# A change to a kernel

A Trainium2 kernel in Tile. Each change is traced through the code before it is run; then its result is given, and at the end why.

## The inputs

From the reference program:

~~~python
D_MODEL = 1024
BATCH = 1
SEQ = 1024
DEPTH = 2
DEC_BATCH = 1
DEC_SEQ = 512
PAST_LEN = 128
N_EVEN = (DEPTH + 1) // 2
N_ODD = DEPTH // 2
BLOCK = 128
ROPE_THETA = 10000.0
EPS = 1e-6
HEAD_DIM = 64
CONV_CH = D_MODEL // 2
CONV_WIDTH = 31
SWA_HEADS = (D_MODEL // 2) // HEAD_DIM
SWA_KV_HEADS = 2
WINDOW = 128
DIFF_HEADS = (D_MODEL // 2) // (2 * HEAD_DIM)
DIFF_WIDTH = DIFF_HEADS * 2 * HEAD_DIM
SSM_INNER = D_MODEL // 2
SSM_HEAD_DIM = 64
SSM_HEADS = SSM_INNER // SSM_HEAD_DIM
SSM_GROUPS = 2
SSM_STATE = 128
SSM_CONV = 5
SSM_CHUNK = 128
SSM_CONV_DIM = SSM_INNER + 2 * SSM_GROUPS * SSM_STATE
EVEN_SPLITS = (2 * CONV_CH, CONV_CH, SWA_HEADS * HEAD_DIM, SWA_KV_HEADS * HEAD_DIM,
               SWA_KV_HEADS * HEAD_DIM, SWA_HEADS * HEAD_DIM)
ODD_SPLITS = (DIFF_WIDTH, DIFF_WIDTH, DIFF_WIDTH, DIFF_WIDTH,
              SSM_INNER, SSM_CONV_DIM, SSM_HEADS, SSM_HEADS)
IN_EVEN = sum(EVEN_SPLITS)
IN_ODD = sum(ODD_SPLITS)
F32 = jnp.float32
~~~

The reference program's inputs, by name, type and shape:

~~~text
x_prompt: float32 [1, 1024, 1024]
x_sample: float32 [1, 512, 1024]
norm_g: float32 [2, 1024]
w_in0: float32 [1, 1024, 2816]
conv_w: float32 [1, 31, 512]
conv_b: float32 [1, 512]
conv_ln_g: float32 [1, 512]
conv_ln_b: float32 [1, 512]
sink: float32 [1, 8]
w_out0: float32 [1, 1024, 1024]
w_in1: float32 [1, 1024, 3600]
lambda_q1: float32 [1, 64]
lambda_k1: float32 [1, 64]
lambda_q2: float32 [1, 64]
lambda_k2: float32 [1, 64]
diff_norm_g: float32 [1, 128]
ssm_conv_w: float32 [1, 5, 1024]
ssm_conv_b: float32 [1, 1024]
dt_bias_f: float32 [1, 8]
dt_bias_b: float32 [1, 8]
a_log_f: float32 [1, 8]
a_log_b: float32 [1, 8]
d_skip: float32 [1, 8]
ssm_norm_g: float32 [1, 512]
w_out1: float32 [1, 1024, 1024]
final_norm_g: float32 [1024]
~~~

## The kernel

This version passes the check below. Parts that the changes do not touch are left out, as marked.

~~~python
import math
from contextlib import ExitStack, nullcontext
import numpy as np
import concourse.bass as bass
import concourse.tile as tile
from concourse import mybir
from concourse._compat import with_exitstack
F32 = mybir.dt.float32
F32R = mybir.dt.float32r
AF = mybir.ActivationFunctionType
ALU = mybir.AluOpType
AX = mybir.AxisListType
PSUM = bass.MemoryType.PSUM
DRAM = bass.MemoryType.DRAM
P = 128
DM = 1024
KT = DM // P
CH = 512
EPS = 1e-6
BIG = -1e30
LAM_INIT = 0.8 - 0.6 * math.exp(-0.3 * 1)
PC_G0, PC_G1, PC_GF, PC_CB, PC_LG, PC_LB = 0, 8, 16, 24, 28, 32
PC_CW = 36
PC_SB = PC_CW + 124
PC_SW = PC_SB + 8
PC_DG = PC_SW + 40
PC_SG = PC_DG + 1
PC_DTB = PC_SG + 4
PC_AL = PC_DTB + 1
NPRM = PC_AL + 1
RW_SINK, RW_DS, RW_LAM = 0, 8, 16
NROW = 16 + 256
PHASES = {
    "A1": (dict(cs=2, a=2, xs=1, fir=3, y6=5), dict(pjx=4, msx=1)),
    "A2": (dict(raw=2, v2=1, k4=3, v4=1, ct=4, ss=1, m2=1, sq=1, pT=5, pr=10, q6=2), dict(pjx=1, s1=3, trx=1)),
    "B1a": (dict(ct=10, ss=1, sq=1, dt=3, m2=3, a=3, y6=2), dict(pjx=4, msx=1)),
    "B1z": (dict(zr=2, zw=8, vw=8), dict(pjx=5)),
    "B1b": (dict(rk=2, lk=4, cs=2, p4=4, x3=2, bc=2, xd=2, y=2, t=1, nx=4, pb=1, yc=2, zt=1), dict(sg=1, msx=2, trx=1)),
    "B2": (dict(k4=4, v2=2, v4=2, q6=2, raw=2, pr=4, m2=2, sq=1, pT=3, ss=1, ct=2), dict(s1=2, trx=1)),
    "O1": (dict(sq=4, ct=16, ss=1, fin=16), dict(pjx=5)),
}
SHARED = dict(wr=3, e2=4, bcs=1)
BANKS = dict(pj=1, tr=1, ms=1)
@with_exitstack
def trunk_kernel(ctx, tc, x_p, x_s, xt_p, xt_s, w0, w1, wz, wdt, wo0, wo1, prm_d, row_d, cos_d, sin_d, cst_d, dlt_d, y_p, y_s):
    nc = tc.nc
    V, S, G, T_ = nc.vector, nc.scalar, nc.gpsimd, nc.tensor
    dma = nc.sync.dma_start
    def pool(name, bufs, **kw):
        return ctx.enter_context(tc.tile_pool(name=name, bufs=bufs, **kw))
# ... lines 51 to 57 left out
    def nm(s):
        cnt[0] += 1
        return f"{s}_{cnt[0]}"
    ph = {}
    def phase(name):
        if "stack" in ph:
            ph["stack"].close()
        st = ExitStack()
        if name is not None:
            ph["sb"], ph["ps"] = PHASES[name]
            kw = {} if not ph.get("on") else {"reuse_waits": "tile"}
            ph["on"] = True
            ph["sbp"] = {t: st.enter_context(tc.tile_pool(name=f"s{name}_{t}", bufs=1, **kw)) for t in ph["sb"]}
            ph["psp"] = {t: st.enter_context(tc.tile_pool(name=f"p{name}_{t}", bufs=1, space=PSUM, **kw))
                         for t in ph["ps"]}
        ph["stack"] = st
    def sb(tag, shape, dt=F32):
        if tag in SHARED:
            return wp.tile(list(shape), dt, tag=tag, name=nm(tag), bufs=SHARED[tag])
        return ph["sbp"][tag].tile(list(shape), dt, tag=tag, name=nm(tag), bufs=ph["sb"][tag])
    def pm(tag, shape=(P, CH)):
        extra = ph["ps"].get(tag + "x", 0)
        if extra:
            n = ph[tag] = (ph.get(tag, -1) + 1) % (BANKS[tag] + extra)
            if n >= BANKS[tag]:
                tag += "x"
        if tag in BANKS:
            return pp.tile(list(shape), F32, tag=tag, name=nm(tag), bufs=BANKS[tag])
        return ph["psp"][tag].tile(list(shape), F32, tag=tag, name=nm(tag), bufs=ph["ps"][tag])
    def x16():
        return xp.tile([P, KT, CH], F32R, tag="x16", name=nm("x16"))
    def tiny(n, tag, bufs=3):
        return tp.tile([P, n], F32, tag=tag, name=nm(tag), bufs=bufs)
    def const(shape, name, src=None, dt=F32):
        t = cp.tile(list(shape), dt, tag=name, name=name)
        if src is not None:
            dma(out=t, in_=src)
        return t
    def dram(shape, name, dt=F32):
        return dp.tile(list(shape), dt, tag=name, name=name)
    PAIR = (P, 2, CH)
    QUAD = (P, 4, P)
    HEADS = (P, 8, 64)
    prm = const([P, NPRM], "prm")
    cst = const([P, 5, P], "cst")
    ident = cst[:, 0, :]
    m_le, m_gt, m_ge, m_lt = (cst[:, i, :] for i in (1, 2, 3, 4))
    ones = const([P, P], "ones")
    V.memset(ones, 1.0)
    mean_w = const([P, P], "mean_w")
    V.memset(mean_w, 1.0 / 512)
    mhalf = const([P, 12], "mhalf")
    V.memset(mhalf, -0.5)
    SQ = [(x_p, y_p, 0, 2), (x_s, y_s, 2, 1)]
    XT = [xt_p, xt_s]
    CHUNKS = [(0, 0), (0, 1), (1, 0)]
    def xin(g):
        s, c = CHUNKS[g]
        return SQ[s][0].rearrange("(k p) t -> p k t", p=P)[:, :, c * CH:(c + 1) * CH]
    def yout(g):
        s, c = CHUNKS[g]
        return SQ[s][1].rearrange("(k p) t -> p k t", p=P)[:, :, c * CH:(c + 1) * CH]
    def pos(g):
        c = CHUNKS[g][1]
        return slice(c * CH, (c + 1) * CH)
    def tok(g):
        return slice(g * CH, (g + 1) * CH)
    TT = 3 * CH
    NBT = TT // P
    R = NBT * 8
    x1d = dram([P, KT, TT], "x1d")
    x2d = dram([P, KT, TT], "x2d")
    catd = [dram([P, KT, TT], f"cat{i}d") for i in range(2)]
    qd = [dram([4, P, TT], f"q{i}d") for i in range(2)]
    kd = [dram([1 if i == 0 else 4, P, TT], f"k{i}d") for i in range(2)]
    vd = [dram([1 if i == 0 else 4, P, NBT, P], f"v{i}d") for i in range(2)]
    gd = [dram([P, 4, TT], f"g{i}d") for i in range(3)]
    xbd = dram([P, NBT, 768], "xbd")
    bcd = dram([P, 4, TT], "bcd")
# ... lines 137 to 140 left out
    def rstd_of(ssq, n, scale, eps=None):
        v = tiny(12, "v")
        if eps is None:
            V.tensor_scalar(out=v[:, 0:n], in0=ssq, scalar1=scale, scalar2=EPS, op0=ALU.mult, op1=ALU.add)
        else:
            V.scalar_tensor_tensor(out=v[:, 0:n], in0=ssq, scalar=scale, in1=eps, op0=ALU.mult, op1=ALU.add)
        r = tiny(12, "r")
        G.tensor_tensor(out=r[:, 0:n], in0=v[:, 0:n], in1=mhalf[:, 0:n], op=ALU.pow)
        return r
    def tok_sum(slabs, n=4, tag="ms"):
        acc = pm(tag, (P, 12))[:, 0:n]
        for t in range(n):
            for i, sl in enumerate(slabs):
                T_.matmul(acc[:, t:t + 1], sl[:, t * P:(t + 1) * P], ones[:, 0:1],
                          start=(i == 0), stop=(i == len(slabs) - 1))
        return acc
    def tok_bcast(r, n=4, copy=True):
        bc = pm("ms", (P, n * P))
        for t in range(n):
            ph["last"] = T_.matmul(bc[:, t * P:(t + 1) * P], r[:, t:t + 1].to_broadcast([P, P]), ident,
                                   start=True, stop=True)
        if not copy:
            return bc
        o = sb("bcs", (P, n * P))
        S.activation(out=o, in_=bc, func=AF.Copy)
        return o
    def split_into(x, xh, xl, eng, g=None):
        if g is None:
            S.activation(out=xh, in_=x, func=AF.Copy)
            eng.tensor_tensor(out=xl, in0=x, in1=xh.bitcast(F32), op=ALU.subtract)
        else:
            S.activation(out=xh, in_=x, func=AF.Copy, scale=g)
            V.scalar_tensor_tensor(out=xl, in0=x, scalar=g, in1=xh.bitcast(F32), op0=ALU.mult, op1=ALU.subtract)
    def scaled(x, gcol, k, bc, n=2):
        for i in range(n):
            V.scalar_tensor_tensor(out=x[:, i, :], in0=x[:, i, :], scalar=prm[:, gcol + k + i:gcol + k + i + 1],
                                   in1=bc, op0=ALU.mult, op1=ALU.mult)
    def wide(tag="y6"):
        return sb(tag, (P, 3, CH)) if tag == "y6" else sb("a", (P, 3, CH + 30))[:, :, 0:CH]
    def tok_load(g):
        sq, c = CHUNKS[g]
        if g:
            slot = xp.tile([P, 4, DM], F32, tag="x16", name=nm("x16"))
# ... lines 184 to 192 left out
    def tok_ssq(xt):
        ssq = tiny(12, "ssq")[:, 0:4]
        for t in range(4):
            S.activation(out=xt[t], in_=xt[t], func=AF.Square, accum_out=ssq[:, t:t + 1])
        return ssq
    def x_load(g, ks):
        x, n = [], 3
        for k in range(ks.start, ks.stop, n):
            m = min(n, ks.stop - k)
            t = wide("a" if g == 1 and k == 6 else "y6")[:, 0:m, :]
            dma(out=t, in_=xin(g)[:, k:k + m, :])
            x += [(t, k, m)]
        return x
    def norm_first(x, ssq, copy=True):
        bc = tok_bcast(rstd_of(ssq, 4, 1.0 / DM), 4, copy)
        gate_ins.append(ph["last"])
        xh, xl = x16(), x16()
        for t, k, n in x:
            for i in range(n):
                scaled(t[:, i:i + 1, :], PC_G0, k + i, bc, 1)
                split_into(t[:, i, :], xh[:, k + i, :], xl[:, k + i, :], G if (k + i) // 3 == 1 else V)
        return xh, xl
    gate_ins = []
    HK = KT // 2
    def load_w(src, n=P, order=(0, 1), early=False):
        r = {}
        for i in order:
            if early:
                raw = sb("xs", (P, HK, P))
                wh, wl = (sb("fir", (P, HK, P), F32R) for _ in range(2))
            else:
                raw = sb("wr", (P, HK, P))[:, :, 0:n]
                wh, wl = (wp.tile([P, HK, P], F32R, tag=tg, name=nm(tg))[:, :, 0:n] for tg in ("wh", "wl"))
            dma(out=raw, in_=src[:, HK * i:HK * i + HK, :])
            S.activation(out=wh, in_=raw, func=AF.Copy)
            G.tensor_tensor(out=wl, in0=raw, in1=wh.bitcast(F32), op=ALU.subtract)
            r[i] = (wh, wl)
        return r
    def proj(w, x, m=P, ks=tuple(range(KT)), after=None, k0=0):
        xh, xl = x
        acc = pm("pj")[0:m, 0:xh.shape[2]]
        if after is None:
            after, held = ph.get("hold"), ks[0:1]
        else:
            held = [k for k in ks if k >= k0]
        for k in ks:
            wh, wl = w[k // HK]
            kk = k % HK
            with nullcontext() if after is None or k not in held else tc.issue_after(after.ins):
                T_.matmul(acc, wh[:, kk, :], xh[:, k, :], start=(k == ks[0]), stop=False)
                T_.matmul(acc, wh[:, kk, :], xl[:, k, :], start=False, stop=False)
                T_.matmul(acc, wl[:, kk, :], xh[:, k, :], start=False, stop=(k == ks[-1]))
        return acc
    phase("A1")
    s = [tok_ssq(tok_load(0))]
    dma(out=prm, in_=prm_d)
    x = [x_load(0, range(0, 3))]
    dma(out=cst, in_=cst_d[:, 0:5, :])
    wg = load_w(w0[1], order=(0,))
    x[0] += x_load(0, range(3, 8))
    wg.update(load_w(w0[1], order=(1,)))
    wv = load_w(w0[0], order=(0,))
    wv.update(load_w(w0[0], order=(1,), early=True))
    xt = [tok_load(1)]
    x += [x_load(1, range(8))]
    xt += [tok_load(2)]
    s += [tok_ssq(xt[0])]
    xn = [norm_first(x[0], s[0], False), norm_first(x[1], s[1])]
    s += [tok_ssq(xt[1])]
    xn += [norm_first(x_load(2, range(8)), s[2])]
    w_first = wg, wv
    rows = const([P, 16], "rows", row_d[0, 0:16].partition_broadcast(P))
    cs_ = {}
    def load_cs():
        for n, src in (("cos", cos_d), ("sin", sin_d)):
            cs_[n] = sb("cs", (P, 1024))
            dma(out=cs_[n], in_=src)
    cr = const([P, 4, P], "cr", dt=F32R)
    ngt = sb("fir", (P, 3, P))
    dma(out=ngt, in_=cst_d[:, 5:8, :])
    V.tensor_copy(out=cr[:, 0, :], in_=ident)
    V.tensor_copy(out=cr[:, 1:4, :], in_=ngt)
    ident_r, neg_lo, neg_hi = cr[:, 0, :], cr[:, 1, :], cr[:, 3, :]
    cwh = const([P, 4, 32], "cwh")
    V.memset(cwh, 0.0)
    V.tensor_scalar(out=cwh[:, :, 0:31], in0=prm[:, PC_CW:PC_CW + 124].rearrange("p (j t) -> p j t", j=4), scalar1=0.5,
                    scalar2=None, op0=ALU.mult)
    cws = const([P, 4, 16], "cws")
    V.tensor_tensor(out=cws, in0=cwh[:, :, 0::2], in1=cwh[:, :, 1::2], op=ALU.add)
    cb2 = const([P, 4], "cb2")
    V.tensor_scalar(out=cb2, in0=prm[:, PC_CB:PC_CB + 4], scalar1=2.0, scalar2=None, op0=ALU.mult)
    dgs = const([P, 1], "dgs")
    V.tensor_scalar(out=dgs, in0=prm[:, PC_DG:PC_DG + 1], scalar1=1.0 - LAM_INIT, scalar2=None, op0=ALU.mult)
    nsink = const([P, 8], "nsink")
    V.tensor_scalar(out=nsink, in0=rows[:, RW_SINK:RW_SINK + 8], scalar1=-1.0, scalar2=None, op0=ALU.mult)
    acoef = const([40, 1], "acoef")
    S.activation(out=acoef, in_=prm[0:40, PC_AL:PC_AL + 1], func=AF.Exp)
    V.tensor_scalar(out=acoef, in0=acoef, scalar1=-1.0, scalar2=None, op0=ALU.mult)
    lt0 = sb("fir", (P, 2, 2, 64))
    dma(out=lt0.rearrange("p a b d -> p (a b d)"), in_=row_d[0, RW_LAM:RW_LAM + 256].partition_broadcast(P))
    lpr = sb("fir", (P, 2, 64))
    V.tensor_tensor(out=lpr, in0=lt0[:, :, 0, :], in1=lt0[:, :, 1, :], op=ALU.mult)
    ls = const([P, 2], "ls")
    V.tensor_reduce(out=ls, in_=lpr, axis=AX.X, op=ALU.add)
    S.activation(out=ls, in_=ls, func=AF.Exp)
    nlam = const([P, 1], "nlam")
    V.tensor_tensor(out=nlam, in0=ls[:, 1:2], in1=ls[:, 0:1], op=ALU.subtract)
    V.tensor_scalar(out=nlam, in0=nlam, scalar1=-LAM_INIT, scalar2=None, op0=ALU.add)
    rk, lk, cyc = [], [], {"n": -1}
    def load_rk():
        t = sb("p4", (P, 768))[0:35]
        dma(out=t, in_=dlt_d)
        for i in range(4):
            if i < 2:
                r = sb("rk", (35, 8, P), F32R)
                for h in range(2):
                    V.tensor_copy(out=r[:, 4 * h:4 * h + 4, :], in_=t[:, 0:512].rearrange("p (a b) -> p a b", a=4))
                rk.append(r)
            l = sb("lk", (35, 2, P), F32R)
            V.tensor_copy(out=l, in_=t[:, 512:768].rearrange("p (a b) -> p a b", a=2))
            lk.append(l)
    def gate(acc, dst):
        t = sb("e2", (P, CH))
        S.activation(out=t, in_=acc, func=AF.Silu)
        dma(out=dst, in_=t)
    def gate2(acc, dst):
        t = sb("e2", (P, CH))
        S.activation(out=t, in_=acc, func=AF.Tanh, scale=0.5)
        V.scalar_tensor_tensor(out=t, in0=t, scalar=1.0, in1=acc, op0=ALU.add, op1=ALU.mult)
        dma(out=dst, in_=t)
    def rope(acc, scale, g, dst):
        cs = pos(g)
        r, rs = sb("e2", (P, CH)), sb("e2", (P, CH))
        S.activation(out=r, in_=acc, func=AF.Copy, scale=scale)
        for b in range(4):
            o = b ^ 1
            dma(out=rs[32 * b:32 * b + 32, :], in_=r[32 * o:32 * o + 32, :])
        V.tensor_tensor(out=r, in0=r, in1=cs_["cos"][:, cs], op=ALU.mult)
        G.tensor_tensor(out=rs, in0=rs, in1=cs_["sin"][:, cs], op=ALU.mult)
        V.tensor_tensor(out=r, in0=r, in1=rs, op=ALU.add)
        dma(out=dst[:, tok(g)], in_=r)
    def to_tok(src, n=4):
        pt = pm("tr", (P, n, P))
        for t in range(n):
            T_.transpose(pt[:, t, :], src[:, t * P:(t + 1) * P], ident)
        return pt
    def vproj(acc, g, dst):
        vt = sb("e2", (P, CH))
        S.activation(out=vt, in_=acc, func=AF.Copy)
        pt = to_tok(vt)
        vo = sb("e2", QUAD)
        S.activation(out=vo, in_=pt, func=AF.Copy)
        dma(out=dst[:, 4 * g:4 * g + 4, :], in_=vo)
    def each(w, fn):
        for g in range(3):
            fn(proj(w, xn[g]), g)
    def padded(pad):
        a = sb("a", (P, 3, CH + 2 * pad))
        for g, o in ((0, 0), (1, pad + CH), (2, 0), (2, pad + CH)):
            V.memset(a[:, g, o:o + pad], 0.0)
        return a
    def halo(a, pad):
        V.tensor_copy(out=a[:, 0, pad + CH:2 * pad + CH], in_=a[:, 1, pad:2 * pad])
        V.tensor_copy(out=a[:, 1, 0:pad], in_=a[:, 0, CH:CH + pad])
    GO = (2, 0, 1)
    cv, cvs = [], {}
    def glu_units(j):
        st_ = {}
        def one(g):
            if g == 0:
                st_["w"] = (load_w(w0[2 * j + 1]), load_w(w0[2 * j])) if j else w_first
                st_["a"] = padded(15)
            wg, wv = st_["w"]
            th = sb("e2", (P, CH))
            S.activation(out=th, in_=proj(wg, xn[g]), func=AF.Tanh, scale=0.5)
            V.scalar_tensor_tensor(out=st_["a"][:, g, 15:15 + CH], in0=th, scalar=1.0, in1=proj(wv, xn[g], after=gate_ins[g + 1] if j == 0 and g < 2 else None, k0=(2, 4, 0)[g]),
                                   op0=ALU.add, op1=ALU.mult)
        return st_, [lambda g=g: one(g) for g in range(3)]
    def conv_units(j, st_):
        def begin():
# ... lines 373 to 384 left out
        def taps(s0, s1):
            a, xs, f = st_["a"], st_["xs"], st_["f"]
            for t in range(s0, s1):
                V.scalar_tensor_tensor(out=f[0], in0=a[:, :, 2 * t + 1:2 * t + 512:2], scalar=cwh[:, j, 2 * t:2 * t + 1],
                                       in1=f[0], op0=ALU.mult, op1=ALU.add)
                if t < 15:
                    V.scalar_tensor_tensor(out=f[1], in0=a[:, :, 2 * t:2 * t + 513:2],
                                           scalar=cwh[:, j, 2 * t + 1:2 * t + 2], in1=f[1], op0=ALU.mult, op1=ALU.add)
                V.scalar_tensor_tensor(out=f[2], in0=xs[:, :, t:t + 256], scalar=cws[:, j, t:t + 1],
                                       in1=f[2], op0=ALU.mult, op1=ALU.add)
        def end():
            f = st_["f"]
            y = sb("y6", (P, 3, CH))
            V.tensor_tensor(out=y[:, :, 1::2], in0=f[0], in1=f[1][:, :, 1:257], op=ALU.add)
            V.tensor_tensor(out=f[0], in0=f[0], in1=f[1][:, :, 0:256], op=ALU.add)
            V.tensor_tensor(out=y[:, :, 0::2], in0=f[2], in1=f[0], op=ALU.subtract)
            cv.append(y)
            if j == 1:
                cvs["s"] = wide()
            if j:
                V.tensor_tensor(out=cvs["s"], in0=cv[0] if j == 1 else cvs["s"], in1=y, op=ALU.add)
        return [begin] + [lambda i=i: taps(i, i + 3) for i in range(1, 16, 3)] + [end]
    def conv_ln():
        sm = cvs["s"]
# ... lines 409 to 424 left out
        for j in range(4):
            dma(out=catd[0][:, j, :], in_=cv[j].rearrange("p g t -> p (g t)"))
    def load_k(src, t0, T):
        kk = []
        for t in range(2):
            lr = slice(64 - 64 * t, 128 - 64 * t)
            raw = sb("raw", (P, T))
            for a in range(2):
                dma(out=raw[64 * a:64 * a + 64], in_=src[64 * t:64 * t + 64, t0:t0 + T])
            kt = sb("k4", (P, T), F32R)
            S.activation(out=kt, in_=raw, func=AF.Copy)
            G.tensor_tensor(out=kt[lr], in0=raw[lr], in1=kt[lr].bitcast(F32), op=ALU.subtract)
            kk.append(kt)
        return kk
    def load_q(n, srcs):
        raw = sb("raw", (P, 2, n))
        for t in range(2):
            for a in range(2):
                srcs(raw[64 * a:64 * a + 64, t], t)
        q = sb("q6", (P, 3, n), F32R)
        S.activation(out=q[:, 0:2], in_=raw, func=AF.Copy)
        for t in range(2):
            hr = slice(64 * t, 64 * t + 64)
            G.tensor_tensor(out=q[hr, 2], in0=raw[hr, t], in1=q[hr, t].bitcast(F32), op=ALU.subtract)
        return q
    def swa_units(s):
        _, _, g0, ncs = SQ[s]
        t0, T = g0 * CH, ncs * CH
        NB = T // P
        st_ = {}
        def start():
            st_["k"] = load_k(kd[0][0], t0, T)
            raw = sb("raw", (P, NB, 2, 64))
            dma(out=raw.rearrange("p b g d -> p b (g d)"), in_=vd[0][0, :, t0 // P:t0 // P + NB, :])
            vt = sb(f"v{NB // 2}", (P, NB, 2, P), F32R)
            S.activation(out=vt[:, :, :, 0:64], in_=raw, func=AF.Copy)
            G.tensor_tensor(out=vt[:, :, :, 64:128], in0=raw, in1=vt[:, :, :, 0:64].bitcast(F32), op=ALU.subtract)
            st_["v"] = vt
            fetch_q(0)
        def fetch_q(b):
            tq = slice(t0 + b * P, t0 + (b + 1) * P)
            q = load_q(CH, lambda d, t: dma(out=d.rearrange("p (j t) -> p j t", j=4),
                                            in_=qd[0][:, 64 * t:64 * t + 64, tq].rearrange("j p t -> p j t")))
            st_["q", b] = q.rearrange("p g (j t) -> p g j t", j=4)
        def scores(b, g):
            kk = st_["k"]
            k0, k1 = max(b - 1, 0), min(b + 2, NB)
            nk = k1 - k0
            if g == 1 and b + 1 < NB:
                fetch_q(b + 1)
            q = st_["q", b]
# ... lines 476 to 483 left out
                          start=False, stop=True)
                mx = nmx[:, j:j + 1]
                V.tensor_reduce(out=mx, in_=o, axis=AX.X, op=ALU.max, negate=True)
                V.tensor_tensor(out=mx, in0=mx, in1=nsink[:, 4 * g + j:4 * g + j + 1], op=ALU.min)
                pr = sb("pr", (P, 384))[:, 0:nk * P]
                S.activation(out=pr, in_=o, func=AF.Exp, bias=mx, accum_out=den[:, j:j + 1])
                prs.append(pr)
            es = tiny(4, "es")
            V.tensor_tensor(out=es, in0=nmx, in1=rows[:, RW_SINK + 4 * g:RW_SINK + 4 * g + 4], op=ALU.add)
            S.activation(out=es, in_=es, func=AF.Exp)
            V.tensor_tensor(out=den, in0=den, in1=es, op=ALU.add)
            V.reciprocal(out=den, in_=den)
            for j in range(4):
                G.tensor_scalar(out=prs[j], in0=prs[j], scalar1=den[:, j:j + 1], scalar2=1.0, op0=ALU.mult,
                                op1=ALU.mult)
        def values(b, g):
            vtok, prs = st_["v"], st_[b, g]
            k0, k1 = max(b - 1, 0), min(b + 2, NB)
            nk = k1 - k0
            hr = slice(64 * g, 64 * g + 64)
            if g == 0:
                st_["o"] = sb("m2", QUAD)
            ot = st_["o"]
            oacc = pm("ms", QUAD)
            for kb in range(nk):
                pt = pm("tr", QUAD)
                for j in range(4):
                    T_.transpose(pt[:, j, :], prs[j][:, kb * P:(kb + 1) * P], ident)
                ph_, pl_ = sb("pT", QUAD, F32R), sb("pT", QUAD, F32R)
                split_into(pt, ph_, pl_, V)
                T_.matmul(oacc, vtok[:, k0 + kb, g, :], ph_, start=(kb == 0), stop=False)
                T_.matmul(oacc, vtok[:, k0 + kb, g, :], pl_, start=False, stop=(kb == nk - 1))
            S.activation(out=ot[hr], in_=oacc[hr], func=AF.Copy)
            V.tensor_tensor(out=ot[hr], in0=ot[hr], in1=oacc[64 - 64 * g:128 - 64 * g], op=ALU.add)
            if g:
                dma(out=catd[0][:, 4:8, t0 + b * P:t0 + (b + 1) * P], in_=ot)
        def unit(i):
            if i < 2 * NB:
                scores(i // 2, i % 2)
            if i:
                values((i - 1) // 2, (i - 1) % 2)
            if i == 2 * NB - 1:
                values(i // 2, i % 2)
        return [start] + [lambda i=i: unit(i) for i in range(2 * NB)]
    KO = {4: tuple(range(8)), 0: (4, 5, 6, 7, 0, 1, 2, 3)}
    def cat_units(st_, cat, gts, g, gcol=None):
        def one(k, first):
            if first:
                st_["c"] = x16(), x16()
            xh, xl = st_["c"]
            t = sb("ct", (P, CH))
            dma(out=t, in_=cat[:, k, tok(g)])
            if k in gts:
                u = sb("ct", (P, CH))
                dma(out=u, in_=gts[k][:, k % 4, tok(g)])
                V.scalar_tensor_tensor(out=t, in0=t, scalar=0.5, in1=u, op0=ALU.mult, op1=ALU.mult)
            gk = None if gcol is None or k < 4 else prm[:, gcol + k - 4:gcol + k - 3]
            split_into(t, xh[:, k, :], xl[:, k, :], V if k % 3 else G, gk)
        ks = KO[0 if gcol else 4]
        return [lambda k=k: one(k, k == ks[0]) for k in ks]
    def out_units(wo, load, res, spill, g, k0, keep=False):
        st_ = {"t": []}
        def tile_(j):
            w = load_w(wo[j], P, (0, 1) if k0 else (1, 0))
            rt = sb("ct" if keep else "e2", (P, CH))
            dma(out=rt, in_=res(g, j))
            V.tensor_tensor(out=rt, in0=proj(w, st_["c"], P, KO[k0]), in1=rt, op=ALU.add)
            if keep:
                st_["t"].append(rt)
            else:
                dma(out=spill[:, j, tok(g)], in_=rt)
            if j == 0:
                st_["ss"] = sb("ss", (P, CH))
                S.activation(out=st_["ss"], in_=rt, func=AF.Square)
            else:
                sq = sb("sq", (P, CH))
                S.activation(out=sq, in_=rt, func=AF.Square)
                V.tensor_tensor(out=st_["ss"], in0=st_["ss"], in1=sq, op=ALU.add)
        return st_, load(st_), [lambda j=j: tile_(j) for j in range(KT)]
    def out_norm(st_, spill, g, gcol, last):
        bc = tok_bcast(rstd_of(tok_sum([st_["ss"]]), 4, 1.0 / DM), 4, False)
        if not last:
            xh, xl = x16(), x16()
        for k in range(KT):
            if st_["t"]:
                t = st_["t"][k]
            else:
                t = sb("ct", (P, CH))
                dma(out=t, in_=spill[:, k, tok(g)])
            V.scalar_tensor_tensor(out=t, in0=t, scalar=prm[:, gcol + k:gcol + k + 1], in1=bc, op0=ALU.mult, op1=ALU.mult)
            if last:
                dma(out=yout(g)[:, k, :], in_=t)
            else:
                split_into(t, xh[:, k, :], xl[:, k, :], V if k % 3 else G)
        if not last:
            xn[g] = (xh, xl)
    def keep_w(src, st_, j):
        if j % 2 == 0:
            st_["b"] = xp.tile([P, KT, 4, P], F32R, tag="x16", name=nm("x16"))
        st_[j] = {}
        for i in (0, 1):
            raw = sb("wr", (P, HK, P))
            dma(out=raw, in_=src[:, HK * i:HK * i + HK, :])
            a, b = (st_["b"][:, HK * i:HK * i + HK, 2 * (j % 2) + v, :] for v in range(2))
            split_into(raw, a, b, G if i else V)
            st_[j][i] = a, b
    def out_last(wo, w, x, res, g, gcol, k0):
        n = CH // 2
        xh, xl = x
        for h in range(2):
            ts = slice(h * n, h * n + n)
            fin, ss = [], None
            for j in range(KT):
                if j not in w:
                    keep_w(wo[j], w, j)
                rt = sb("fin", (P, n))
                dma(out=rt, in_=res(g, j)[:, ts])
                acc = proj(w[j], (xh[:, :, ts], xl[:, :, ts]), P, KO[k0])
                V.tensor_tensor(out=rt, in0=acc, in1=rt, op=ALU.add)
                fin.append(rt)
                sq = sb("sq", (P, n))
                S.activation(out=sq, in_=rt, func=AF.Square)
                if ss is None:
                    ss = sq
# ... lines 608 to 610 left out
            for k in range(KT):
                V.scalar_tensor_tensor(out=fin[k], in0=fin[k], scalar=prm[:, gcol + k:gcol + k + 1], in1=bc,
                                       op0=ALU.mult, op1=ALU.mult)
                dma(out=yout(g)[:, k, ts], in_=fin[k])
    def xbc(j):
# ... lines 616 to 622 left out
        V.tensor_scalar(out=acc, in0=a[:, :, 0:CH], scalar1=prm[:, wc:wc + 1],
                        scalar2=prm[:, PC_SB + j:PC_SB + j + 1], op0=ALU.mult, op1=ALU.add)
# ... lines 625 to 630 left out
        if j < 6:
            for g in range(3):
                pt = to_tok(acc[:, g, :])
                vo = sb("m2", QUAD)
                S.activation(out=vo, in_=pt, func=AF.Copy)
                dma(out=xbd[:, 4 * g:4 * g + 4, j * P:(j + 1) * P], in_=vo)
    def tok_units(n, evac):
        hi, lo = [], []
        def start():
            for i in range(4):
                raw = sb("zr", (P, 2, CH))
                dma(out=raw, in_=wz[n, :, 2 * i:2 * i + 2, :])
                h, l = (sb("zv"[n] + "w", (P, 2, CH), F32R) for _ in range(2))
                for a in range(2):
                    split_into(raw[:, a, :], h[:, a, :], l[:, a, :], V if a else G)
                    hi.append(h[:, a, :])
                    lo.append(l[:, a, :])
        def one(g, t):
            xh, xl = xn[g]
            ts = slice(t * P, (t + 1) * P)
            acc = pm("pj")
            for k in range(KT):
                T_.matmul(acc, xh[:, k, ts], hi[k], start=(k == 0), stop=False)
                T_.matmul(acc, xh[:, k, ts], lo[k], start=False, stop=False)
                T_.matmul(acc, xl[:, k, ts], hi[k], start=False, stop=(k == KT - 1))
            evac(acc, 4 * g + t)
        return [start] + [lambda g=g, t=t: one(g, t) for g in GO for t in range(4)]
    def v_evac(acc, b):
        vo = sb("e2", (P, CH))
        S.activation(out=vo, in_=acc, func=AF.Copy)
        dma(out=vd[1][:, :, b, :].rearrange("h p d -> p h d"), in_=vo.rearrange("p (h d) -> p h d", h=4))
    a_t = cp.tile([P, 2, NBT, 8], F32, tag="a_t", name="a_t")
    d_t = cp.tile([P, 2, NBT, 8], F32, tag="d_t", name="d_t")
    ed = cp.tile([P, 2, 3, NBT, 8], F32, tag="ed", name="ed")
    def dtproj():
# ... lines 666 to 670 left out
        V.scalar_tensor_tensor(out=e, in0=xb, scalar=-1.0, in1=xb, op0=ALU.mult, op1=ALU.max)
        S.activation(out=e, in_=e, func=AF.Exp, scale=-1.0)
        V.tensor_scalar(out=u, in0=e, scalar1=1.0, scalar2=None, op0=ALU.add)
        V.scalar_tensor_tensor(out=e, in0=u, scalar=-1.0, in1=e, op0=ALU.add, op1=ALU.subtract)
        S.activation(out=u, in_=u, func=AF.Ln)
        V.tensor_tensor(out=u, in0=u, in1=e, op=ALU.subtract)
        V.scalar_tensor_tensor(out=u, in0=xb, scalar=0.0, in1=u, op0=ALU.max, op1=ALU.add)
        V.tensor_scalar(out=e, in0=u, scalar1=acoef, scalar2=None, op0=ALU.mult)
        for g in range(3):
            for src, dst in ((u, d_t), (e, a_t)):
                pt = pm("ms", (P, 4, 40))
                for t in range(4):
                    T_.transpose(pt[:, t, :], src[:, g, t * P:(t + 1) * P], ident[0:40, 0:40])
                for f in range(2):
                    V.tensor_copy(out=dst[:, f, 4 * g:4 * g + 4, :], in_=pt[:, :, 32 * f:32 * f + 8])
        for f, mats in enumerate(((m_le, m_gt, ones), (m_ge, m_lt, ones))):
            pd = pm("ms", (P, 3, NBT, 8))
# ... lines 688 to 690 left out
        V.tensor_tensor(out=ed[:, :, 1], in0=ed[:, :, 1], in1=d_t, op=ALU.mult)
# ... lines 692 to 709 left out
    def bch(a):
        return a.unsqueeze(2).to_broadcast([P, 8, 64])
    def ssd_units(s):
        _, _, g0, ncs = SQ[s]
        b0, NB = g0 * 4, ncs * 4
        st_ = {"prev": None}
        def load_x(b):
            t = sb("x3", (P, 768))
            dma(out=t, in_=xbd[:, b0 + b, :])
            return t
# ... lines 720 to 734 left out
        def back(b):
            if b == NB - 1:
                st_["prev"] = None
            state(load_x(b), b, 1)
            dma(out=pvd[:, b0 + b - 1, :], in_=st_["prev"].rearrange("p h d -> p (h d)"))
        def main(b):
# ... lines 741 to 772 left out
            V.tensor_tensor(out=y, in0=y, in1=yd, op=ALU.add)
            prevs = [st_["prev"], None]
            if b < NB - 1:
                pb = sb("pb", HEADS)
                dma(out=pb, in_=pvd[:, b0 + b, :].rearrange("p (h d) -> p h d", h=8))
                prevs[1] = pb
            for f in range(2):
                if prevs[f] is None:
                    continue
                yo = pm("ms", HEADS)
                for g in range(2):
                    T_.matmul(yo[:, 4 * g:4 * g + 4, :], bc[:, 2 + g, :], prevs[f][:, 4 * g:4 * g + 4, :],
                              start=True, stop=True)
                t = sb("t", HEADS)
                V.tensor_tensor(out=t, in0=yo, in1=bch(ed[:, f, 0, b0 + b, :]), op=ALU.mult)
                V.tensor_tensor(out=y, in0=y, in1=t, op=ALU.add)
            if b < NB - 1:
                state(xb, b, 0)
            yf = y.rearrange("p h d -> p (h d)")
            z = sb("zt", (P, CH))
            dma(out=z, in_=zd[:, b0 + b, :])
            V.tensor_tensor(out=yf, in0=yf, in1=z, op=ALU.mult)
            ssq = tiny(12, "ssq")[:, 0:1]
            S.activation(out=z, in_=yf, func=AF.Square, accum_out=ssq)
            r = rstd_of(ssq, 1, 1.0 / 512)
            V.tensor_scalar(out=yf, in0=yf, scalar1=r[:, 0:1], scalar2=None, op0=ALU.mult)
            pt = to_tok(yf)
            yc = sb("yc", QUAD)
            S.activation(out=yc, in_=pt, func=AF.Copy)
            dma(out=catd[1][:, 4:8, (b0 + b) * P:(b0 + b + 1) * P], in_=yc)
        return [lambda b=b: back(b) for b in range(NB - 1, 0, -1)] + [lambda b=b: main(b) for b in range(NB)]
    def diff_kv(s, h):
        _, _, g0, ncs = SQ[s]
        t0, T = g0 * CH, ncs * CH
        NB = T // P
        vt = sb(f"v{NB // 2}", (P, NB, P))
        kk = load_k(kd[1][h], t0, T)
        dma(out=vt, in_=vd[1][h, :, t0 // P:t0 // P + NB, :])
        return kk, vt
    def diff_q(g, h):
        return load_q(CH, lambda d, t: dma(out=d, in_=qd[1][h, 64 * t:64 * t + 64, tok(g)]))
    df = {"end": []}
    def diff_end():
        for o, h, g in df["end"]:
            pt = to_tok(o.rearrange("p c d -> p (c d)"))
            S.activation(out=o.rearrange("p c d -> p (c d)"), in_=pt.rearrange("p c q -> p (c q)"), func=AF.Copy, scale=dgs)
            dma(out=catd[1][:, h, tok(g)], in_=o.rearrange("p c d -> p (c d)"))
        df["end"] = []
    def diff_fetch(s, h, c):
        if c == 0:
            df["kv", s, h] = diff_kv(s, h)
        df["q", s, h, c] = diff_q(SQ[s][2] + c, h)
    def diff_units(s, h, after):
        _, _, g0, ncs = SQ[s]
        NB = 4 * ncs
        st_ = {}
        def block(b):
            if b % 4 == 1:
                if b // 4 + 1 < ncs:
                    diff_fetch(s, h, b // 4 + 1)
                elif after is not None:
                    diff_fetch(*after, 0)
            kk, vtok = df["kv", s, h]
            q = df["q", s, h, b // 4]
            if b % 4 == 0:
                st_["o"], st_["e"], st_["s"] = sb("m2", QUAD), tiny(4, "e4"), tiny(4, "s4")
            qs = slice((b % 4) * P, (b % 4 + 1) * P)
            nmx, den = tiny(2, "nmx2"), tiny(2, "den2")
            prs, o = [], None
            for t in range(2):
                hr = slice(64 * t, 64 * t + 64)
                if ncs > 1 or t == 0:
                    o = pm("s1", PAIR)
                for kc in range(ncs):
                    ks = slice(kc * CH, (kc + 1) * CH)
                    d = o[:, kc if ncs > 1 else t, :]
                    ph["seen"] = T_.matmul(d, q[:, t, qs], kk[t][:, ks], start=True, stop=False)
                    T_.matmul(d, q[hr, 2, qs], kk[t][hr, ks], start=False, stop=True)
                if ncs > 1:
                    V.tensor_reduce(out=nmx[:, t:t + 1], in_=o, axis=AX.XY, op=ALU.max, negate=True)
                elif t:
                    V.tensor_reduce(out=nmx, in_=o, axis=AX.X, op=ALU.max, negate=True)
                if ncs > 1 or t:
                    for u in ((t,) if ncs > 1 else (0, 1)):
                        pr = sb("pr", (P, ncs, CH))
                        S.activation(out=pr, in_=o if ncs > 1 else o[:, u:u + 1, :], func=AF.Exp, bias=nmx[:, u:u + 1],
                                     accum_out=den[:, u:u + 1])
                        prs.append(pr)
            V.tensor_scalar(out=st_["e"][:, b % 4:b % 4 + 1], in0=den[:, 0:1], scalar1=den[:, 0:1], scalar2=EPS,
                            op0=ALU.mult, op1=ALU.mult)
            V.reciprocal(out=den[:, 1:2], in_=den[:, 1:2])
            V.scalar_tensor_tensor(out=den[:, 1:2], in0=den[:, 1:2], scalar=nlam, in1=den[:, 0:1], op0=ALU.mult,
                                   op1=ALU.mult)
            V.scalar_tensor_tensor(out=prs[0], in0=prs[1], scalar=den[:, 1:2], in1=prs[0], op0=ALU.mult, op1=ALU.add)
            oacc = pm("ms", (P, P))
            for kc in range(ncs):
                pt = to_tok(prs[0][:, kc, :])
                pT = sb("pT", QUAD)
                S.activation(out=pT, in_=pt, func=AF.Copy)
                for i in range(4):
                    kt = 4 * kc + i
                    T_.matmul(oacc, pT[:, i, :], vtok[:, kt, :], start=(kt == 0), stop=(kt == NB - 1))
            o, c = st_["o"], b % 4
            S.activation(out=o[:, c, :], in_=oacc, func=AF.Square, accum_out=st_["s"][:, c:c + 1])
            S.activation(out=o[:, c, :], in_=oacc, func=AF.Copy)
            if c == 3:
                r = rstd_of(st_["s"], 4, 1.0 / P, st_["e"])
                G.tensor_tensor(out=o, in0=o, in1=r[:, 0:4].unsqueeze(2).to_broadcast([P, 4, P]), op=ALU.mult)
                df["end"].append((o, h, g0 + b // 4))
        def unit(b):
            block(b)
            if b % 4 == 2:
                diff_end()
        return [lambda b=b: unit(b) for b in range(NB)]
    def merge(a, f):
        na, nf, j = len(a), len(f), 0
        for i, u in enumerate(a):
            u()
            while j < nf and (j + 1) * na <= (i + 1) * nf:
                f[j]()
                j += 1
        for u in f[j:]:
            u()
    def spread(a, groups, hold=None):
        at = [[] for _ in range(len(a) + 1)]
        for f, p0, p1 in groups:
            for i, u in enumerate(f):
                at[min(len(a), p0 + i * (p1 - p0) // len(f))].append(u)
        seen = []
        for i, u in enumerate(a):
            run(at[i])
            u()
            seen.append(ph.get("seen"))
            ph["hold"] = seen[-1 - hold] if hold is not None and len(seen) > hold else None
        run(at[-1])
        ph["hold"] = None
    def tile_units(i, w, fn, order=(2, 0, 1)):
        st_ = {}
        def one(g):
            if g == order[0]:
                st_["w"] = load_w(w[i])
            fn(proj(st_["w"], xn[g]), g)
        return [lambda g=g: one(g) for g in order]
    N3 = (0, 1, 2)
    def kqv0(i):
        if i == 0:
            return tile_units(8, w0, lambda acc, g: rope(acc, 1.0, g, kd[0][0]), N3)
        if i == 1:
            return tile_units(9, w0, lambda acc, g: vproj(acc, g, vd[0][0]), N3)
        return tile_units(8 + i, w0, lambda acc, g: rope(acc, 0.125, g, qd[0][i - 2]), N3)
    def ag(j):
        return tile_units(18 + j, w0, lambda acc, g: gate2(acc, gd[0][:, j, tok(g)]), N3)
    def bg(j, order=N3):
        return tile_units(14 + j, w0, lambda acc, g: gate2(acc, gd[1][:, j, tok(g)]), order)
    def run(us):
        for u in us:
            u()
    gl = [glu_units(j) for j in range(4)]
    cu = [conv_units(j, gl[j][0]) for j in range(4)]
    run(gl[0][1])
    load_cs()
    q = [kqv0(i) for i in range(6)]
    merge(gl[1][1] + q[0], cu[0])
    merge(gl[2][1] + q[1], cu[1])
    merge(gl[3][1] + q[2], cu[2])
    merge(q[3] + q[4] + q[5], cu[3])
    conv_ln()
    run(ag(0) + ag(1))
    phase("A2")
    res0 = lambda g, j: xin(g)[:, j, :]
    so = [out_units(wo0, lambda st_, g=g: cat_units(st_, catd[0], {k: gd[k // 4] for k in range(8)}, g), res0, x1d, g, 4) for g in range(3)]
    uS, uP = swa_units(1), swa_units(0)
    merge(uS + uP[:3], ag(2) + ag(3) + bg(0) + bg(1) + bg(2, (2,)) + bg(3, (2,)))
    f, c = bg(2, (0, 1)) + bg(3, (0, 1)), so[2][1]
    merge(uP[3:10], c[0:2] + f[0:1] + c[2:4] + f[1:2] + c[4:6] + f[2:3] + c[6:] + f[3:])
    run(so[0][1])
    spread(uP[10:], [(so[2][2], 2, 7)], 2)
    out_norm(so[2][0], x1d, 2, PC_G1, False)
    phase("B1a")
    run(so[0][2])
    run(so[1][1])
    out_norm(so[0][0], x1d, 0, PC_G1, False)
    run(so[1][2])
    out_norm(so[1][0], x1d, 1, PC_G1, False)
    dtproj()
    for j in range(8):
        xbc(j)
    def kq1(h):
        return (tile_units(8 + 2 * h, w1, lambda acc, g: rope(acc, 1.0, g, kd[1][h]))
                + tile_units(9 + 2 * h, w1, lambda acc, g: rope(acc, 0.125, g, qd[1][h])))
    def cg(h):
        return tile_units(16 + h, w1, lambda acc, g: gate2(acc, gd[2][:, h, tok(g)]))
    phase("B1z")
    zu, vu = tok_units(0, lambda acc, b: gate(acc, zd[:, b, :])), tok_units(1, v_evac)
    run(zu[:6] + vu[:1] + zu[6:] + vu[1:])
    phase("B1b")
    load_cs()
    load_rk()
    sS, sP = ssd_units(1), ssd_units(0)
    units = []
    for i in range(0, 16):
        units += sP[i:i + 1] + (sS[i // 2:i // 2 + 1] if i % 2 == 0 else [])
    fl = kq1(0) + kq1(1) + kq1(2) + kq1(3)
    merge(units[:14], fl[:4])
    merge(units[14:], fl[4:])
    phase("B2")
    res1 = lambda g, j: x1d[:, j, tok(g)]
    so = [out_units(wo1, lambda st_, g=g: cat_units(st_, catd[1], {k: gd[2] for k in range(4)}, g, PC_SG), res1, x2d, g, 0, g == 0) for g in range(3)]
    dS = [u for h in range(4) for u in diff_units(1, h, (1, h + 1) if h < 3 else (0, 0))]
    dP = [u for h in range(4) for u in diff_units(0, h, (0, h + 1) if h < 3 else None)]
    diff_fetch(1, 0, 0)
    spread(dS + dP, [
        (cg(0) + cg(1), 3, 16),
        (cg(2) + cg(3), 17, 32),
        (so[2][1], 32, 36),
        (so[2][2], 36, 48),
        (so[0][1][:7], 40, 44)])
    diff_end()
    run(so[0][1][7:])
    out_norm(so[2][0], x2d, 2, PC_GF, True)
    phase("O1")
    run(so[1][1])
    w = {}
    run(so[0][2][:4])
    for j in range(4):
        so[0][2][4 + j]()
        keep_w(wo1[j], w, j)
    out_norm(so[0][0], x2d, 0, PC_GF, True)
    out_last(wo1, w, so[1][0]["c"], res1, 1, PC_GF, 0)
    phase(None)
def _tiles(w, cols):
    n = len(cols) // 128
    a = np.asarray(w)[:, cols].reshape(8, 128, n, 128)
    return np.ascontiguousarray(a.transpose(2, 1, 0, 3))
def _cols(v):
    return np.asarray(v).reshape(-1, 128).T
def _rope_tables():
    inv = (np.float32(1.0) / np.power(np.float32(10000.0), np.arange(0, 64, 2, dtype=np.float32) / np.float32(64)))
    f = np.arange(1024, dtype=np.float32)[:, None] * inv.astype(np.float32)[None, :]
    c, s = np.cos(f.astype(np.float64)).T, np.sin(f.astype(np.float64)).T
    cos = np.concatenate([c, c, c, c], axis=0).astype(np.float32)
    sin = np.concatenate([-s, s, -s, s], axis=0).astype(np.float32)
    return np.ascontiguousarray(cos), np.ascontiguousarray(sin)
def _consts():
    i = np.arange(128)
    r, c = i[:, None], i[None, :]
    big = np.float32(BIG)
    m = [r == c, r <= c, r > c, r >= c, r < c]
    m = [a.astype(np.float32) for a in m]
    m.append(np.where(c < r, big, np.float32(0)))
    m.append(np.zeros_like(m[-1]))
    m.append(np.where(c > r, big, np.float32(0)))
    return np.ascontiguousarray(np.stack(m, axis=1).astype(np.float32))
def _delta():
    d = np.zeros((35, 6, 128), np.float32)
    for i in range(3):
        for h in range(4):
            d[4 * i + h, h] = 1.0
    d[32:35, 4:6] = 1.0
    return np.ascontiguousarray(d.reshape(35, 768))
def kernel(**inputs):
    import concourse.bacc as _bacc
    from concourse.bass_utils import run_bass_kernel_spmd as _run
    inp = {k: np.asarray(v) for k, v in inputs.items()}
    ar = np.arange
    w_in0, w_in1 = inp["w_in0"][0], inp["w_in1"][0]
    o_ag, o_q, o_k, o_v, o_bg = 1024, 1536, 2048, 2176, 2304
    hp = np.concatenate([np.concatenate([64 * j + ar(64), 64 * (4 + j) + ar(64)]) for j in range(4)])
    c0 = []
# ... lines 1042 to 1051 left out
    wo0 = inp["w_out0"][0][np.concatenate([ar(512), 512 + hp])]
    wo1 = inp["w_out1"][0]
    prm = np.zeros((128, NPRM), np.float32)
    prm[:, PC_G0:PC_G0 + 8] = _cols(inp["norm_g"][0])
# ... lines 1056 to 1065 left out
    prm[:, PC_DG] = inp["diff_norm_g"][0]
    prm[:, PC_SG:PC_SG + 4] = _cols(inp["ssm_norm_g"][0])
    prm[0:8, PC_DTB], prm[32:40, PC_DTB] = inp["dt_bias_f"][0], inp["dt_bias_b"][0]
    prm[0:8, PC_AL], prm[32:40, PC_AL] = inp["a_log_f"][0], inp["a_log_b"][0]
# ... lines 1070 to 1072 left out
    arrays = {
# ... lines 1074 to 1082 left out
        "in_wo0": _tiles(wo0, ar(1024)),
        "in_wo1": _tiles(wo1, ar(1024)),
        "in_prm": prm,
        "in_row": np.ascontiguousarray(row.astype(np.float32)),
# ... lines 1087 to 1092 left out
    args = [nc.dram_tensor(k, v.shape, mybir.dt.from_np(v.dtype), kind="ExternalInput").ap() for k, v in arrays.items()]
    for k, n in (("out_p", 1024), ("out_s", 512)):
        args.append(nc.dram_tensor(k, (1024, n), F32, kind="ExternalOutput").ap())
# ... lines 1096 to 1100 left out
~~~

## The check

Each version is built for the chip and then run in the instruction-level simulator with its race detector on. The run must end, and the outputs must be finite and agree with the reference within bounds. A version can fail by a data race, a semaphore race, a deadlock, NaN or inf, wrong values, a read of memory that it has not written, or a refusal by the build. The simulator fills memory that was never written with NaN and refuses most reads of bytes that still belong to an earlier tile. Tile gives a tile its slot at its first write; tiles of one tag take their slots in the order in which the code first writes them, while other ready work may be reordered; a deadlock over slots is found when the kernel is built.

## Change 1, to the kernel above

~~~diff
--- before.py
+++ after.py
@@ -816,8 +816,10 @@
         for o, h, g in df["end"]:
             pt = to_tok(o.rearrange("p c d -> p (c d)"))
             S.activation(out=o.rearrange("p c d -> p (c d)"), in_=pt.rearrange("p c q -> p (c q)"), func=AF.Copy, scale=dgs)
-            dma(out=catd[1][:, h, tok(g)], in_=o.rearrange("p c d -> p (c d)"))
+            df["out"] = lambda o=o, h=h, g=g: dma(out=catd[1][:, h, tok(g)], in_=o.rearrange("p c d -> p (c d)"))
         df["end"] = []
+    def diff_out():
+        df.pop("out", lambda: None)()
     def diff_fetch(s, h, c):
         if c == 0:
             df["kv", s, h] = diff_kv(s, h)
@@ -881,6 +883,8 @@
                 df["end"].append((o, h, g0 + b // 4))
         def unit(b):
             block(b)
+            if b % 4 == 0:
+                diff_out()
             if b % 4 == 2:
                 diff_end()
         return [lambda b=b: unit(b) for b in range(NB)]
@@ -984,16 +988,15 @@
     spread(dS + dP, [
         (cg(0) + cg(1), 3, 16),
         (cg(2) + cg(3), 17, 32),
-        (so[2][1], 32, 36),
-        (so[2][2], 36, 48),
-        (so[0][1][:7], 40, 44)])
+        (so[2][1], 32, 36), (so[2][2], 36, 48), (so[0][1][:4], 36, 38), (so[0][1][4:7], 41, 41)])
     diff_end()
+    diff_out()
     run(so[0][1][7:])
     out_norm(so[2][0], x2d, 2, PC_GF, True)
     phase("O1")
     run(so[1][1])
     w = {}
-    run(so[0][2][:4])
+    run(so[0][2][0:4])
     for j in range(4):
         so[0][2][4 + j]()
         keep_w(wo1[j], w, j)
~~~

### Trace

1. The diff, hunk by hunk.
 - `diff_end`: the store of `o` to `catd[1][:, h, tok(g)]` is no longer issued. It becomes a closure in the single key `df["out"]`.
 - New `diff_out`: pops `df["out"]` and calls it, or does nothing.
 - `unit(b)`: calls `diff_out()` after `block(b)` when `b % 4 == 0`. `diff_end()` stays at `b % 4 == 2`.
 - `spread` groups: `so[0][1][:7]` at 40..44 becomes `[:4]` at 36..38 and `[4:7]` at 41. These touch tags `x16` and `ct`, DRAM `catd[1]` and `gd[2]`.
 - After `spread`: `diff_end()` is followed by a new `diff_out()`.
 - `[:4]` becomes `[0:4]`, the same slice.

2. Timetable of the units. `dS` is 4 heads of NB = 4, which gives 16 units. `dP` is 4 heads of NB = 8, which gives 32. Units 0..47 make twelve chunks of four, with chunk n covering units 4n..4n+3. Chunks 0..3 are g = 2 with h = 0..3. Chunks 4..11 are (h0,g0), (h0,g1), (h1,g0), (h1,g1), (h2,g0), (h2,g1), (h3,g0), (h3,g1). All chunk starts are multiples of four, so `b % 4` equals the unit number mod 4.

3. First trips. Unit 0 calls `diff_out` with no key, so nothing happens. Unit 2 calls `diff_end` on an empty list. Unit 3 (`c == 3`) appends chunk 0. Unit 4 calls `diff_out`, still with no key. Unit 6 runs `diff_end`, which transposes and scales chunk 0 and sets `df["out"]`. Unit 8 issues the chunk 0 store. So chunk n is appended at 4n+3, scaled at 4n+6 and stored at 4n+8.

4. Does the lambda capture late? `lambda o=o, h=h, g=g:` binds all three at creation, so the stored tile and indices are those of that chunk. That part is sound.

5. Slots of `m2`: B2 gives `m2=2`. Chunk 2 takes the slot of chunk 0, and its first write is `S.activation(out=o[:, c, :], in_=oacc, func=AF.Square, ...)` in `block` of unit 8. The chunk 0 store is issued after that block. Can the two wait on each other? The store needs only the ACT scale of unit 6, which precedes the Square on ACT, and it sits on the SP queue. Nothing the store needs depends on the new `o`. It is ready work that may go ahead, and the write then waits for it. No cycle follows from the printed lines.

6. Middle trip. Chunk 8 (h2,g0) covers units 32..35, is scaled at 38 and stored in unit 40. Chunk 9 (h2,g1) covers 36..39, is scaled at 42 and stored in unit 44. Each store pops the key before the next `diff_end` at 4n+10, so no overwrite happens here.

7. Readers inside `spread`. `at[i]` runs before unit i.
 - `so[2][1]` at 32..36 reads g = 2. Its latest head, h3, is chunk 3, stored in unit 20: ordered.
 - `so[0][1][:4]` follows `KO[0]`, so it is k = 4..7, rows from the SSD stage, stored in phase B1b: ordered.
 - `so[0][1][4:7]` is k = 0, 1, 2 before unit 41. Row 2 of g = 0 is chunk 8, stored in unit 40: ordered by a single unit. Rows 0 and 1 are chunks 4 and 6, stored in units 24 and 32. The gates in `gd[2]` come from `cg(0)`..`cg(3)`, all placed by unit 32.

8. The earlier allocation of `x16` for g = 0, at 36 rather than 40. The buffer count of `xp` is on a left-out line, so no total can be formed. The order among tiles of that tag is unchanged: the pair of `so[2]` first at 32, the pair of `so[0]` next, and no other `x16` between. The last readers of the old `xn` tiles are the `cg` units, issued before unit 32. For tag `ct`, each `t` and `u` is consumed in its own unit.

9. Last trips, where the question is whether every closure is popped.
 - Unit 43: chunk 10 (h3,g0) is appended.
 - Unit 44: `diff_out` stores chunk 9.
 - Unit 46: `diff_end` scales chunk 10 and sets `df["out"]` to its store.
 - Unit 47: chunk 11 (h3,g1) is appended, and `47 % 4 == 3` calls neither function.
 - The pop for chunk 10 would fall in unit 48, which does not exist.
 - After `spread`, `diff_end()` comes first. It scales chunk 11 and assigns `df["out"]` again, replacing the unpopped chunk 10 closure. `diff_out()` then stores chunk 11 only.

 The store of chunk 10 to `catd[1][:, 3, tok(0)]` is therefore never issued. No name reaches the lost lambda afterwards.

10. Does another line write those bytes? `catd[1]` is its own DRAM tile with its own name. In the printed lines its writers are `main`, at rows `4:8`, and this deferred store. Row 3 for tokens 0..511 has no writer. Part of `main` is left out, but its printed store goes to rows 4..7.

11. Who reads them? `run(so[0][1][7:])` is the eighth entry of `KO[0]`, k = 3, for g = 0: `dma(out=t, in_=cat[:, k, tok(g)])`. It loads a full [128, 512] block that was never written. Next comes `V.scalar_tensor_tensor(out=t, in0=t, scalar=0.5, in1=u, op0=ALU.mult, op1=ALU.mult)`, then `split_into` into `xh[:, 3, :]` and `xl[:, 3, :]`. The phase O1 projections `so[0][2]` multiply these for every j, so all output channels of tokens 0..511 of the first sequence are touched.

12. How it shows. The simulator fills unwritten memory with NaN, and the refusal described for stale bytes concerns an earlier tile's bytes. No earlier tile is printed as sharing this DRAM buffer. The load thus brings NaN into SBUF, and the arithmetic carries it on. The remaining reader, `so[1][1]` for g = 1, needs chunks 5, 7, 9 and 11, stored in units 28, 36 and 44 and by the final `diff_out`. It is sound.

13. Weighing. The lost store is certain on every schedule, because it is decided while the Python is traced. The slot reuse of `m2` closed and the moved readers are ordered, so nothing earlier competes. The forecast is a failure through NaN from never-written `catd[1][:, 3, tok(0)]`. Being reported as the unwritten read itself (G) is the nearest alternative.

Verdict before the run: it produces NaN or inf (chance of passing: 3 in 100).

### Result

The version produced NaN or inf.

~~~text
NonfiniteError: cat1d_83 has 65536 nan elements, 100%
~~~

## Trying a fix

Step 9 found it: the last `diff_end()` replaces chunk 10's unissued closure. The 65536 elements of `cat1d_83` are 128 x 512, the whole block that `run(so[0][1][7:])` loads, hence 100%. A repair can issue that store before the key is reassigned.

~~~diff
--- before.py
+++ after.py
@@ -990,4 +990,5 @@
         (cg(2) + cg(3), 17, 32),
         (so[2][1], 32, 36), (so[2][2], 36, 48), (so[0][1][:4], 36, 38), (so[0][1][4:7], 41, 41)])
+    diff_out()
     diff_end()
     diff_out()
~~~

The first `diff_out()` pops chunk 10's store, and the second still pops chunk 11's, so all twelve stores are issued before `run(so[0][1][7:])`. No tile is added: chunks 10 and 11 hold the two `m2` slots and no later chunk asks for one. The failing version already built, so a slot deadlock is unlikely. A fault in phase O1, after the NaN read, could still be hidden, but its printed code is little changed. Chance of passing: 95 in 100.

The patched version passed the check.

The run confirms that the extra `diff_out()` closes the fault and that phase O1 hid no further one that this check sees; the patched version was not run on a chip. The patch cures: chunk 10's store is issued before the key is assigned again. It keeps the deferral, the moved readers and the timetable of `spread`. The printed code shows no other place to mend.

## Why change 1 failed

The rule is from the code: one key holds one pending closure, so a second assignment before a pop loses the first. Before the change `diff_end` issued the `dma` inside its own loop, so scaling a chunk and storing it could not come apart, and the trailing `diff_end()` needed no pop ahead of it. A chip would be harmed too, since no instruction stores those bytes and the load takes whatever the DRAM held (not run).

The trace in hindsight. The forecast was right, and step 9 decided it; the timetable of steps 3 and 6 holds on a recount. Step 5's slot question is settled for this build: the failing version was built and simulated, and the patched version passed with the same deferral. The doubt in steps 12 and 13 over how the unwritten read is reported is settled too. The message names the DRAM tile itself, so the check likely fired at the load; the spread through the projections is not shown. Step 8 left the `xp` count open because that line is left out; the pass shows that the earlier `x16` pair fits.

To carry over. When a store is deferred into a single pending slot, list every assignment and every pop through the last loop trip and the code after the loop, and check that no assignment meets an unpopped one.
